# A change to a kernel

A Trainium2 kernel in Tile. Each change is traced through the code before it is run; then its result is given, and at the end why.

## The inputs

From the reference program:

~~~python
D_MODEL = 2048
BATCH = 1
SEQ = 256
DEPTH = 1
D_MIX = D_MODEL
D_NSA = D_MIX // 2
D_CONV = D_MIX - D_NSA
HEAD_DIM = 64
N_HEADS = D_NSA // HEAD_DIM
N_KV = 4
HPG = N_HEADS // N_KV
CMP_LEN = 32
CMP_STRIDE = 16
CMP_HIDDEN = 256
SLC_LEN = 64
N_SLC_SEL = 16
WINDOW = 512
Q_BLOCK = 128
FORCE_BONUS = 1.0e4
CONV_WIDTH = 31
PEER_HEADS = 8
N_KEYS = 128
N_EXPERTS = N_KEYS * N_KEYS
PK_DIM = 256
PK_HALF = PK_DIM // 2
PK_TOPK = 16
PEER_BLOCK = 128
Q_COLS = N_HEADS * HEAD_DIM
KV_COLS = 6 * N_KV * HEAD_DIM
GATE_COLS = 3 * N_HEADS
CONV_COLS = 2 * D_CONV
D_IN = Q_COLS + KV_COLS + GATE_COLS + CONV_COLS
LN_EPS = 1e-5
DN_ALPHA = (2 * DEPTH) ** 0.25
DN_BETA = (8 * DEPTH) ** -0.25
kernel_name = "hybrid_nsa_conformer_peer_block"
_drawn_inputs = setup_inputs
def setup_inputs(seed: int = 0) -> dict:
    key = jax.random.key(seed)
    ks = jax.random.split(key, 24)
    f32 = jnp.float32
    L = DEPTH
    def nrm(k, shape, scale):
        return jax.random.normal(k, shape, f32) * scale
    return {
        "x": nrm(ks[0], (BATCH, SEQ, D_MODEL), 1.0),
        "w_in": nrm(ks[1], (L, D_MODEL, D_IN), D_MODEL ** -0.5),
        "cmp_pos_k": nrm(ks[2], (L, CMP_LEN, HEAD_DIM), 0.1),
        "cmp_w1_k": nrm(ks[3], (L, CMP_LEN * HEAD_DIM, CMP_HIDDEN), (CMP_LEN * HEAD_DIM) ** -0.5),
        "cmp_w2_k": nrm(ks[4], (L, CMP_HIDDEN, HEAD_DIM), CMP_HIDDEN ** -0.5),
        "cmp_pos_v": nrm(ks[5], (L, CMP_LEN, HEAD_DIM), 0.1),
        "cmp_w1_v": nrm(ks[6], (L, CMP_LEN * HEAD_DIM, CMP_HIDDEN), (CMP_LEN * HEAD_DIM) ** -0.5),
        "cmp_w2_v": nrm(ks[7], (L, CMP_HIDDEN, HEAD_DIM), CMP_HIDDEN ** -0.5),
        "dw_w": nrm(ks[8], (L, CONV_WIDTH, D_CONV), CONV_WIDTH ** -0.5),
        "dw_b": nrm(ks[9], (L, D_CONV), 0.02),
        "conv_ln_g": 1.0 + nrm(ks[10], (L, D_CONV), 0.02),
        "conv_ln_b": nrm(ks[11], (L, D_CONV), 0.02),
        "w_out": nrm(ks[12], (L, D_MIX, D_MODEL), D_MIX ** -0.5 * DN_BETA),
        "ln1_g": 1.0 + nrm(ks[13], (L, D_MODEL), 0.02),
        "ln1_b": nrm(ks[14], (L, D_MODEL), 0.02),
        "peer_wq": nrm(ks[15], (L, D_MODEL, PEER_HEADS * PK_DIM), D_MODEL ** -0.5),
        "peer_keys": nrm(ks[16], (L, PEER_HEADS, 2, N_KEYS, PK_HALF), PK_HALF ** -0.5),
        "peer_u": nrm(ks[17], (L, N_EXPERTS, D_MODEL), D_MODEL ** -0.5),
        "peer_v": nrm(ks[18], (L, N_EXPERTS, D_MODEL), DN_BETA * PEER_HEADS ** -0.5),
        "ln2_g": 1.0 + nrm(ks[19], (L, D_MODEL), 0.02),
        "ln2_b": nrm(ks[20], (L, D_MODEL), 0.02),
    }
def setup_inputs(seed=0):
    import zlib
    import numpy as np
    out = dict(_drawn_inputs(seed))
    spreads = {}
    factors = {'cmp_pos_k': 181.481,
     'cmp_w1_k': 12.275,
     'cmp_pos_v': 16.786,
     'dw_b': 4.576,
     'conv_ln_g': 19.225,
     'conv_ln_b': 38.232,
     'ln2_g': 24.559,
     'ln2_b': 24.294,
     'cmp_w2_k': 4.532}
    for name, (base, spread) in spreads.items():
        noise = np.random.default_rng([zlib.crc32(name.encode()), seed]).standard_normal(out[name].shape)
        drawn = base * np.exp(spread * noise) if base else spread * noise
        out[name] = __import__('jax').numpy.asarray(drawn.astype(out[name].dtype))
    for name, factor in factors.items():
        out[name] = (out[name] * factor).astype(out[name].dtype)
    return out
~~~

## The kernel

This version passes the check below. Parts that the changes do not touch are left out, as marked.

~~~python
from contextlib import ExitStack
from itertools import count
import concourse.bass as bass
import concourse.tile as tile
from concourse import mybir
from concourse.masks import make_identity
from concourse._compat import with_exitstack
F32 = mybir.dt.float32
F32R = mybir.dt.float32r
BF = mybir.dt.bfloat16
I32 = mybir.dt.int32
U32 = mybir.dt.uint32
AF = mybir.ActivationFunctionType
OP = mybir.AluOpType
AX = mybir.AxisListType
PSUM = bass.MemoryType.PSUM
DRAM = bass.MemoryType.DRAM
P = 128
T = 256
D = 2048
KD = D // P
H = 16
G = 4
HD = 64
NCMP = 15
CONV = 31
NCT = 8
PH = 8
TOPK = 16
EPS = 1e-5
ALPHA = 2.0 ** 0.25
NEG = -3.0e38
BIG = 1.0e33
# ... lines 34 to 40 stand in the diff
UK = UD // P
HC = D // 2
HK = HC // P
UV = 6 * P
BIGM = 2.0 ** 100
VC = D - GC
EGS = 40
WQBG = 5
GBUFS = 3
GMORE = 2
GAHEAD = 2
RAHEAD = 3
REARLY = 2
LATE = 58
PSS = 2
BDVE = 4
QP = 36
PACE = 1
WQ0 = 1
XPOOL = 1
WQDVE = 2
HLB = 4
UHB = 2
URB = 4
WARM = 8
WEND = 2.0
SWAP = 1
CATCH = 2
SLAST = 5
SA = 3
HOP = 0.2
DM = 1.5
AG = 0.0
QB = 4
KDV = 0
def weight_pieces():
    def halves(w, c0):
        return [(w, r, c0, 8, 256) for r in (0, 1024)]
    def quarters(w, rows, c0, n):
        return [(w, r, c0, 4, n) for r in range(0, rows, 512)]
    out = []
    for i in range(4):
        out += halves("w_in", 2608 + 256 * i) + halves("w_in", 3632 + 256 * i)
    for c0 in (1024, 1280, 1536, 2048, 1792, 0):
        out += halves("w_in", c0)
    out += quarters("w_in", 2048, 2304, 304)
    for c0 in (256, 512, 768):
        out += halves("w_in", c0)
    out += [("w_out", 1024, cb * 256, 8, 256) for cb in range(8)]
    for cb in (2, 3, 0, 1):
        out += quarters("w_out", 1024, cb * 512, 512)
    for h in range(PH):
        out += halves("peer_wq", h * 256)
    return out
WEIGHTS = weight_pieces()
SMALLS = {"vec": 24, "taps": 248, "pos_k": 16, "pos_v": 16, "w2_k": 128, "w2_v": 128}
FIXED = {"dm": 512, "bc": 480, "vd": 1}
def columns(table):
    at, out = 0, {}
    for name, n in table.items():
        out[name] = slice(at, at + n)
        at += n
    return out, at
@with_exitstack
def tile_hybrid_block(
    ctx: ExitStack,
    tc: tile.TileContext,
    x, x_cols, w_pieces, w1s_, smalls, marks, fixed, quads, ln1_g, ln1_b, keys, u_dense, u_rows, v_dense, v_rows_, ln2_g, ln2_b, out,
    dbg=None, stop=None,
):
    nc = tc.nc
    x = x[0]
    out = out[0]
    dbg = dbg or {}
    def dump(name, ap):
        if name in dbg:
            nc.sync.dma_start(dbg[name], ap)
    def flat3(t, a, b):
        return t[:, : a * b].rearrange("p (a b) -> p a b", b=b)
    const = ctx.enter_context(tc.tile_pool(name="const", bufs=1))
    dram = ctx.enter_context(tc.tile_pool(name="dram", bufs=1, space=DRAM))
    pb = ctx.enter_context(tc.tile_pool(name="pb", bufs=1, side="right"))
    keep = ctx.enter_context(ExitStack())
    slota = keep.enter_context(tc.tile_pool(name="slota", bufs=1, side="right"))
    front = ctx.enter_context(ExitStack())
    slots = front.enter_context(tc.tile_pool(name="slots", bufs=1))
    stream = front.enter_context(tc.tile_pool(name="stream", bufs=2))
    aset = ctx.enter_context(ExitStack())
    pa = aset.enter_context(tc.tile_pool(name="pa", bufs=1, side="right"))
    wk = aset.enter_context(tc.tile_pool(name="wk", bufs=2, side="right"))
    apsum = ctx.enter_context(ExitStack())
    psa = apsum.enter_context(tc.tile_pool(name="psa", bufs=1, space=PSUM))
    psb = apsum.enter_context(tc.tile_pool(name="psb", bufs=PSS, space=PSUM))
    cpsum = ctx.enter_context(ExitStack())
    psc = cpsum.enter_context(tc.tile_pool(name="psc", bufs=1, space=PSUM, side="right"))
# ... lines 136 to 144 left out
    raws, parts = {}, {}
# ... lines 146 to 158 left out
    def spawn(name, gen):
        streams.append([clock, gen, name])
# ... lines 161 to 201 left out
    def add_piece(which, r0, c0, kn, n, dve, subs, done=None, need=None):
        i = len(pieces)
        assert WEIGHTS[i] == (which, r0, c0, kn, n)
        pieces.append((w_pieces[i * P:(i + 1) * P, :kn * n], kn, n, dve, subs, done, need))
    def load_to(i):
        nonlocal loaded
        while loaded <= min(i, len(pieces) - 1):
            if loaded in raws:
# ... lines 210 to 216 left out
            raws[loaded] = raw
            loaded += 1
    def high_to(u):
        nonlocal cut
        while cut <= min(u, 2 * len(pieces) - 1):
# ... lines 222 to 229 left out
            nc.scalar.activation(hi[:, :m], raws[i][:, s * m:s * m + m], AF.Copy)
            highs.append((cut, hi, ac(m)))
            cut += 1
    def low_to(u):
        while highs and highs[0][0] <= u:
# ... lines 235 to 238 left out
            src = raws[i][:, s * m:s * m + m]
# ... lines 240 to 288 left out
    def chunk(t, k, s=slice(None)):
        k0 = t[0].shape[1]
        return t[0][:, k, s] if k < k0 else t[1][:, k - k0, s]
    def chunks(t, k, n, s):
        k0 = t[0].shape[1]
        return t[0][:, k:k + n, s] if k < k0 else t[1][:, k - k0:k - k0 + n, s]
    def add_cols(w, c0, t, name, dve, done):
        box = []
        def part(half, sub, ct, pair):
            def fn(hi, lo):
                if not box:
                    box.append(flat3(acc_tile(name), 2, 256))
                th, tl = t
                cs = slice(ct * P, ct * P + P)
                for kk in (2 * pair, 2 * pair + 1):
# ... lines 304 to 307 left out
        for half in range(2):
            subs = [[part(half, sub, ct, pair) for ct in range(2) for pair in range(2)]
# ... lines 310 to 313 left out
    def add_rows(w, rows, cols, n, lhs, name, dve, done, need=None):
# ... lines 315 to 319 left out
        def part(q, sub, tt, pair):
            def fn(hi, lo):
# ... lines 322 to 326 left out
                for kk in range(g * pair, g * pair + g):
# ... lines 328 to 332 left out
        for q in range(np_):
            subs = [[part(q, sub, tt, pair) for tt in range(2) for pair in range(kn // 2 // g)]
                    for sub in range(2)]
            r0 = rows[q * kn] * P
            add_piece(w, r0, cols, kn, n, dve, subs,
# ... lines 338 to 404 left out
    def conv_norm(conv):
# ... lines 406 to 416 left out
        for i in range(4):
            c2 = conv[:, 2 * i:2 * i + 2]
            nc.vector.tensor_tensor(c2, c2, mb, op=OP.subtract)
            sq.append(wk.tile([P, 576], F32, name=f"sq{i}", tag="u", bufs=4)[:, :2 * T])
# ... lines 421 to 433 left out
        nc.scalar.activation(rstd, var[:, :T], AF.Sqrt, bias=epst, scale=1.0)
# ... lines 435 to 441 left out
        for i in range(5):
            if i < 4:
                c2 = conv[:, 2 * i:2 * i + 2]
                nc.vector.tensor_tensor(c2, c2, rb, op=OP.mult)
                for ct in (2 * i, 2 * i + 1):
                    nc.scalar.activation(conv[:, ct], conv[:, ct], AF.Silu,
                                         bias=vecs[:, 16 + ct:17 + ct], scale=vecs[:, 8 + ct:9 + ct])
                cs = slice(8 + 2 * i, 10 + 2 * i)
                nc.scalar.activation(ch[:, cs], c2, AF.Copy)
                late.append((cs, c2, ac(1024, dv(512), 3)))
# ... lines 452 to 568 left out
    def query_in(qb):
        def done(a):
            qTs[qb] = wk.tile([P, 2, T], F32, name=f"qT{qb}", tag="qT", bufs=QB)
            nc.scalar.activation(qTs[qb], a, AF.Copy, scale=HD ** -0.5)
# ... lines 573 to 577 left out
    def late_loads():
# ... lines 579 to 583 left out
        raw = raws[first_wq] = slota.tile([P, UK * T], F32, name="wq0raw", tag="t_h")[:, :2048]
        nc.sync.dma_start(raw, pieces[first_wq][0])
    def attend():
# ... lines 587 to 591 left out
        cTs, live, pos, ctime = {}, {}, {}, {}
# ... lines 593 to 598 left out
        def compressed(g):
# ... lines 600 to 624 left out
            def scale():
                nc.vector.tensor_reduce(sm[:, 1], cs, axis=AX.X, op=OP.add)
                nc.vector.reciprocal(sm[:, 1], sm[:, 1])
                nc.vector.tensor_tensor(sm[:, 1], sm[:, 1], gates[:, :, g * 4:g * 4 + 4, 0], op=OP.mult)
                nc.vector.tensor_tensor(cs, cs, spread(sm[:, 1]), op=OP.mult)
                return dv(400, 0, 4)
# ... lines 631 to 646 left out
            yield scale()
# ... lines 648 to 673 left out
        def powers(u, ready):
# ... lines 675 to 680 left out
            return ac(sc.shape[-1] * 4, ready, 6)
# ... lines 682 to 704 left out
        def combine(u):
# ... lines 706 to 721 left out
            if tt == 1:
                mixed.append((g * 2 + hp_, pos[0], t))
# ... lines 724 to 732 left out
        side = None
# ... lines 734 to 745 left out
        def beside():
            nonlocal side
            if side and next(side, None) is None:
                side = None
        for u in range(n + 2):
# ... lines 751 to 768 left out
            if u % per == per - 1 and u < n - 1:
                yield from wait(f"q{u // per + 1}")
                yield box["qt"]
                assert side is None
                side = compressed(u // per + 1)
# ... lines 774 to 779 left out
        assert side is None
# ... lines 781 to 815 left out
    if True:
# ... lines 817 to 830 left out
        for c in range(8):
            split_x(2 * c, 2 * c + 2)
            (i, r), (u, s) = divmod(c, 4), divmod(c, 2)
            if s == 0:
                firsts.append([stream.tile([P, 1024], F32R, name=f"{n}{i}_{u % 2}", tag=n, bufs=HLB)
                               for n in ("hi", "lo")])
            hi, lo = (t[:, s * 512:s * 512 + 512] for t in firsts[u])
            src = raws[i][:, r * 512:r * 512 + 512]
# ... lines 839 to 860 left out
    zk = front.enter_context(tc.tile_pool(name="zk", bufs=1, reuse_waits="tile"))
    upool = ctx.enter_context(ExitStack())
    ga = upool.enter_context(tc.tile_pool(name="ga", bufs=GBUFS, reuse_waits="tile", side="right"))
# ... lines 864 to 866 left out
    zz = zz_.enter_context(tc.tile_pool(name="zz", bufs=1, reuse_waits="tile"))
# ... lines 868 to 880 left out
    tk = tks.enter_context(tc.tile_pool(name="tk", bufs=2, reuse_waits="tile", side="right"))
# ... lines 882 to 914 left out
    def route_steps(h, tt, banked=False):
        v12, f12 = v12s[:, tt, h], f12s[:, tt, h]
        i1p, efp = i1[:, tt, h], None
        if banked:
# ... lines 919 to 921 left out
            first = other[:, :TOPK]
            nc.scalar.activation(first, v12[:, 0], AF.Copy)
            i1p, efp = (bank[:, i * TOPK:(i + 1) * TOPK] for i in range(2))
            yield
        else:
            first = v12[:, 0]
            cand = tk.tile(bshape, F32, name=f"cand{h}{tt}", tag="cand", bufs=1)
        nc.vector.tensor_tensor(cand, along(first), across(v12[:, 1]), op=OP.add)
# ... lines 930 to 985 left out
    def gather(i, last=False):
        tt, c = pairs[i]
        ring = next(r for r in (rings[:1] if last else rings[::-1]) if r[2] < r[1])
        ring[2] += 1
        gather_to(i, (ring[0] or ga).tile([P, UG], F32, name=f"gu{tt}_{c}", tag="gu"), ring)
    def gather_to(i, gt, ring):
        tt, c = pairs[i]
        gts[i] = gt, ring
# ... lines 994 to 996 left out
    def dot(i):
        tt, c = pairs[i]
        assert yrow["tt"] in (None, tt)
        gt, ring = gts.pop(i)
        ring[2] -= 1
# ... lines 1002 to 1015 left out
        for tt in range(2):
# ... lines 1017 to 1064 left out
        for tt in range(2):
            mixed_one(cb, tt, acc[tt])
    def early_split():
        for u in range(2 * first_wq, 2 * first_wq + 2):
            i, s = divmod(u, 2)
            src = raws[i][:, s * 1024:s * 1024 + 1024]
# ... lines 1071 to 1085 left out
    def y_stats(tt):
        nc.scalar.activation(rs[:, tt:tt + 1], mv[:, tt, 1:2], AF.Sqrt, bias=epst, scale=1.0)
# ... lines 1088 to 1100 left out
    def y_shift(cb, tt, n=1):
# ... lines 1102 to 1107 left out
    def y_norm(cb):
# ... lines 1109 to 1113 left out
        for tt in range(2):
            nc.scalar.activation(zts[cb, tt], y_part(cb, tt), AF.Identity, bias=nmu[:, tt:tt + 1],
                                 scale=rs[:, tt:tt + 1])
# ... lines 1117 to 1121 left out
    def y_turn(cb, tt, low=True, tag="S"):
# ... lines 1123 to 1129 left out
        at = min(max(UK - cb * 4, 0), 4)
# ... lines 1131 to 1141 left out
    if True:
# ... lines 1143 to 1152 left out
        for tt in range(2):
# ... lines 1154 to 1178 left out
        lows.append(y_turn(0, 1, False, "T"))
# ... lines 1180 to 1190 left out
        for tt in range(2):
# ... lines 1192 to 1222 left out
        psy = yps.enter_context(tc.tile_pool(name="psy", bufs=1, space=PSUM, side="right", reuse_waits="tile"))
# ... lines 1224 to 1235 left out
        for h in range(1, PH):
            for half in range(2):
# ... lines 1238 to 1247 left out
                if half == 1:
                    shortlist(h - 1, scores.pop(h - 1))
                    budget -= 4.2
                    if h - 1 < REARLY:
                        st = route_steps(h - 1, 0, True)
                        soft.extend([(0.9, lambda st=st: next(st, None))] + [(0.75, lambda st=st: next(st, None))] * 8)
                        soft.append((0.0, lambda h=h: indexed.append(h - 1)))
# ... lines 1255 to 1259 left out
                if (h, half) == (3, 0):
                    zz_.close()
                    pu = us_.enter_context(tc.tile_pool(name="pu", bufs=2, reuse_waits="tile", side="right"))
# ... lines 1263 to 1275 left out
        for tt, s in four:
            nc.scalar.activation(last[tt, s], sp[:, tt * 2 + s], AF.Copy)
    apsum.close()
    psu = ups.enter_context(tc.tile_pool(name="psu", bufs=2, space=PSUM, reuse_waits="tile"))
    front.close()
    def fetch(tt):
        yrow["held"] = ga.tile([P, UG], F32, name=f"yrow{tt}", tag="gu")
# ... lines 1283 to 1290 left out
    wp = wpool.enter_context(tc.tile_pool(name="wp", bufs=1, reuse_waits="tile"))
    W = wp.tile([P, T, P], F32, name="W")
    gbs = ctx.enter_context(ExitStack())
    rings.append([gbs.enter_context(tc.tile_pool(name="gb", bufs=GMORE, reuse_waits="tile")), GMORE, 0])
# ... lines 1295 to 1309 left out
    first = issued
    rest = 2 * P - first
    ending = first + rest - LATE + GAHEAD - 6
# ... lines 1313 to 1342 left out
        for tt in range(2):
# ... lines 1344 to 1349 left out
        for tt in range(2):
# ... lines 1351 to 1359 left out
        tt, b = divmod(q, 32)
# ... lines 1361 to 1364 left out
        tt, b = divmod(q, 32)
# ... lines 1366 to 1372 left out
        tt, b = divmod(q, 32)
# ... lines 1374 to 1384 left out
    if True:
        for j in range(P):
# ... lines 1387 to 1390 left out
            upto = min(first + (rest - LATE) * (j + 1) // P + GAHEAD, 2 * P)
# ... lines 1392 to 1407 left out
        rings.pop()
    manual.close()
    dump("gs", gs)
    gbs.close()
    us_.close()
    assert yrow["tt"] == 1
    more = [t[:, i * UG:i * UG + UG]
            for t in [slota.tile([P, UK * T], F32, name=f"more{n}", tag=f"t_{n}") for n in "hl"]
            for i in range(UK * T // UG)]
    yx = more.pop()
    spare = list(more)
    xs = ctx.enter_context(ExitStack())
    px = xs.enter_context(tc.tile_pool(name="px", bufs=2, reuse_waits="tile"))
    gxs = ctx.enter_context(ExitStack())
    gx = gxs.enter_context(tc.tile_pool(name="gx", bufs=1, reuse_waits="tile"))
    spare.extend(gx.tile([P, UG], F32, name=f"gx{n}") for n in range(4))
    def to_cols(src, name, bank=5):
        pt = bank if not isinstance(bank, int) else banks[bank]
        nc.tensor.transpose(pt[:, :P], src, ident)
        return pt[:, :P]
    pts, xps = {}, {}
    def ext_hot(q, pair=False, first=0):
        hp, r = (banks[first + q % 2], (RT, RH)[q % 2]) if pair else (banks[2], RT)
        nc.tensor.matmul(hp, lhsT=taps[r], rhs=bts[q // NB][r, :, q % NB], start=True, stop=True)
        return hp
    def ext_relu(q, hp, pair=False):
        pts[q] = flat3(slots_[q % 4 if pair else q % 3], 4, P)
        nc.scalar.activation(pts[q], flat3(hp, 4, P), AF.Relu, bias=1.0)
    def ext_mask(q, pair=False):
        xps[q], r = (banks[2 + q % 4], (RX, R1)[q % 2]) if pair else (banks[3 + q % 2], RX)
        nc.tensor.matmul(xps[q], lhsT=frow["ext", q // NB][r, q % NB], rhs=quad[r], start=True, stop=False)
    def ext(q):
        hot, wq_ = pts.pop(q), group(W, q)
        for j in range(4):
            nc.tensor.matmul(xps[q][:, j * P:(j + 1) * P], lhsT=hot[:, j], rhs=wq_[:, j],
                             start=False, stop=j == 3)
    def ext_max(q):
        nc.vector.tensor_reduce(group(ha, q), flat3(xps.pop(q), 4, P), axis=AX.X, op=OP.max)
    hvts = {}
    def weight_sums(tt):
        hp = to_cols(hv[:, tt], f"hvT{tt}", more_banks[1] if tt else 5)
        ht = ha[:, tt * P:tt * P + P]
        nc.vector.tensor_tensor(ht, ht, hp, op=OP.add)
    def weight_gelu(tt):
        ht = ha[:, tt * P:tt * P + P]
        nc.scalar.activation(ht, ht, AF.Gelu_apprx_tanh)
    def weight_gates(tt):
        ts = slice(tt * P, tt * P + P)
        nc.vector.tensor_tensor(wT[:, ts], ha[:, ts], gT[:, ts], op=OP.mult)
    def weight_rows(tt):
        nc.scalar.activation(wv[:, tt], to_cols(wT[:, tt * P:(tt + 1) * P], f"wvT{tt}",
                                                more_banks[0] if tt else 5), AF.Copy)
    ohs, oas, pos = {}, {}, {}
    def sc_hot(m, pair=False):
        o = 2 * (m % 2) if pair else 0
        for n, (which, r) in enumerate(((1, R2), (0, RX)) if o else ((1, R1), (0, R0))):
            nc.tensor.matmul(banks[o + n], lhsT=frow["sc", m // NB][r, m % NB], rhs=quad[r],
                             start=True, stop=True)
        pos[m] = banks[o], banks[o + 1]
    def sc_relu(m, pair=False):
        ohs[m] = slots_[m % 4 if pair else 3 + m % 2]
        nc.scalar.activation(ohs[m], pos[m][0], AF.Relu, bias=1.0)
    def sc_val(m, pair=False):
        oas[m] = flat3((slots_[5], *more_slots, slots_[4], slots_[6])[m % 4] if pair else slots_[5 + m % 2], 4, P)
        ww, pp = group(wT, m), pos.pop(m)[1]
        wb = ww.rearrange("p (j o) -> p j o", o=1).to_broadcast([P, 4, P])
        nc.vector.scalar_tensor_tensor(oas[m], flat3(pp, 4, P), 0.0, wb, op0=OP.is_equal, op1=OP.mult)
    def sc(m, pair=False):
        sp = (banks[4:6] + more_banks)[m % 4] if pair else banks[5]
        oh, oa = ohs.pop(m), oas.pop(m)
        for j in range(4):
            nc.tensor.matmul(sp[:, j * P:(j + 1) * P], lhsT=oh[:, j * P:(j + 1) * P], rhs=oa[:, j],
                             start=True, stop=True)
        return sp
    def sc_keep(m, sp, vector=False):
        if vector:
            nc.vector.tensor_copy(group(W, m), flat3(sp, 4, P))
        else:
            nc.scalar.activation(group(W, m), flat3(sp, 4, P), AF.Copy)
    psv = ctx.enter_context(ExitStack())
# ... lines 1488 to 1495 stand in the diff
        pool, bufs = (vps[1], GVX) if turn % (GVB // GVX + 1) == 1 else (vr_, GVB)
        gvs[j, tt] = pool.tile([P, GC], F32, name=f"gv{j}_{tt}", tag="gv", bufs=bufs)
        nc.gpsimd.indirect_dma_start(
            out=gvs[j, tt], out_offset=None, in_=v_rows_,
            in_offset=bass.IndirectOffsetOnAxis(ap=fl(e4, tt)[:, j:j + 1], axis=0))
    def v_sum(j, tt, engine):
        engine.scalar_tensor_tensor(pg[:, tt], gvs.pop((j, tt)), wv[:, tt, j:j + 1], pg[:, tt],
                                    op0=OP.mult, op1=OP.add)
    def v_rest(j):
        if j >= P - 3:
            return []
        if j in AHEAD:
            return [(j, 1)] + [LATER[i] for i in LATER if i == j]
        return [(j, tt) for tt in range(2)]
    def v_load(j):
        v_raw(j)
        for pair in v_rest(j):
            v_fetch(*pair)
    nb = len(blocks)
    halves_ = {}
    def v_rows(p, tt):
        if p not in halves_:
            halves_[p] = [vps[p % 2].tile([P, T, 2], F32R, name=f"w{x}{p}", tag=f"w{x}") for x in "hl"]
        s = slice(0, T) if tt is None else slice(tt * P, tt * P + P)
        wh, wl = (t[:, s] for t in halves_[p])
        src = W[:, s, 2 * p:2 * p + 2]
        nc.scalar.activation(wh, src, AF.Copy)
        nc.vector.tensor_tensor(wl, src, wh.bitcast(F32), op=OP.subtract)
    def v_cols(j, s, early=False):
        src, vhl = raws[j], parts.setdefault(j, [])
        if not vhl:
            vhl.extend(vps[j % 2].tile([P, VC], F32R, name=f"v{x}{j}", tag=f"v{x}") for x in "hl")
        vh, vl = (t[:, s] for t in vhl)
        if early:
            nc.gpsimd.tensor_copy(vh, src[:, s])
        else:
            nc.scalar.activation(vh, src[:, s], AF.Copy)
        whole = s == slice(0, VC)
        for e, c in ((nc.vector, slice(0, 1024)), (nc.gpsimd, slice(1024, VC))) if whole else \
                ((nc.gpsimd if early else nc.vector, s),):
            vh, vl = (t[:, c] for t in vhl)
            e.tensor_tensor(vl, src[:, c], vh.bitcast(F32), op=OP.subtract)
    def v_split(j):
        if j % 2 == 0:
            v_rows(j // 2, None)
        v_cols(j, slice(0, VC))
    def ahead_jobs():
        def get(k):
            return lambda: v_fetch(AHEAD[k], 0)
        def scale(k):
            j = AHEAD[k]
            return lambda: nc.scalar.activation(gvs[j, 0], gvs[j, 0], AF.Copy, scale=wv[:, 0, j:j + 1])
        def add(k):
            return lambda: nc.gpsimd.tensor_tensor(gacc[:, 0], gacc[:, 0], gvs.pop((AHEAD[k], 0)), op=OP.add)
        def cols(b):
            return lambda: v_cols(0, slice(*blocks[b]), True)
        def first(j, tt):
# ... lines 1553 to 1563 stand in the diff
        u_keep(P - 1)
    ups.close()
    psx = xs.enter_context(tc.tile_pool(name="psx", bufs=1, space=PSUM, reuse_waits="tile"))
    banks = [psx.tile([P, 512], F32, name=f"bank{i}") for i in range(6)]
    slots_ = [px.tile([P, 512], F32, name=f"slot{i}", bufs=1) for i in range(7)]
    more_banks, more_slots = [], []
    late = []
    def x_dot(q):
        nonlocal done
        i, done = done, done + 1
        gt, ring = gts[i]
        owed["n"] += i0 <= i < 2 * P - 4 and i % 3 == XPOOL
        if owed["n"] and i0 <= i and not NQ // 2 <= q < NQ // 2 + 3:
            owed["n"] -= 1
            nc.gpsimd.tensor_tensor(gt, gt, yx, op=OP.mult)
            late.append((q, i))
            return
        dot(i)
        spare.append(ga.tile([P, UG], F32, name=f"spare{i}", tag="gu") if i < i0 else gt)
    def x_sum():
        _, i = late.pop(0)
        tt, c = pairs[i]
        gt = gts.pop(i)[0]
        nc.scalar.activation(gt, gt, AF.Copy, accum_out=hv[:, tt, c:c + 1])
        spare.append(gt)
    def x_dots(q, n):
        nonlocal issued
        while late and late[0][0] <= q - 4:
            x_sum()
        while done < n:
            while done == issued:
                if not spare:
                    x_sum()
                gather_to(issued, spare.pop(0), [None, 0, 0])
                issued += 1
            x_dot(q)
        while spare and issued < 2 * P:
            gather_to(issued, spare.pop(0), [None, 0, 0])
            issued += 1
    manual = ctx.enter_context(ExitStack())
    manual.enter_context(tc.manual_schedule())
    if True:
        for q, hp in enumerate([ext_hot(q, True, 4) for q in range(2)]):
            ext_relu(q, hp, True)
        u_left = 2 * P - done
        i0, d0, owed = issued, done, {"n": 0}
        def due(q):
            pace = q + 1 + PACE * max(0, q - LAG)
            return min(2 * P, d0 + -(-u_left * pace // (NQ - 1 + PACE * (NQ - 2 - LAG))))
        def loads(q):
            m = q - LAG
            if q == 0 or (q % NB == 2 and q + 6 < NQ):
                hot_load(q + (4 if q == 0 else 6))
            if q % NB == 0 and q + NB < NQ:
                feat_load("ext", q + NB, *(((0, 0), (RX, R1)) if q + NB < QP else ((0,), (RX,))))
            if q == 0:
                nc.sync.dma_start(yx, y_dram[:, 1, UD:])
            if m + 12 >= 0 and (m + 12) % NB == 0 and m + 12 < NQ:
                feat_load("sc", m + 12, *(((1, 0, 1, 0), (R1, R0, R2, RX)) if m + 12 + NB > NQ - QP
                                         else ((1, 0), (R1, R0))))
        for q in range(0, QP, 2):
            loads(q)
            loads(q + 1)
            hps_ = [ext_hot(p, True) for p in (q + 2, q + 3)]
            for p in (q, q + 1):
                ext_mask(p, True)
            if q:
                ext_max(q - 2)
                ext_max(q - 1)
            if q == NQ // 2 + 2:
                weight_gates(0)
            for p, hp in zip((q + 2, q + 3), hps_):
                ext_relu(p, hp, True)
            for p in (q, q + 1):
                ext(p)
                x_dots(p, due(p))
            if q == NQ // 2:
                weight_sums(0)
                weight_gelu(0)
        for q in range(QP, NQ + 1):
            m = q - LAG
            loads(q)
            if q < NQ:
                sc_hot(m + 1)
                sc_relu(m + 1)
            else:
                more_slots = [px.tile([P, 4 * NB * P], BF, name="slot7", tag="bt").bitcast(F32)[:, :512]]
                for p in (m + 1, m + 2):
                    sc_hot(p, True)
                    sc_relu(p, True)
            for p in range(q - 2 if q == QP else q - 1, q):
                ext_max(p)
            if q + 2 < NQ:
                ext_relu(q + 2, ext_hot(q + 2))
            if q < NQ:
                sc_val(m + 1)
                ext_mask(q)
                ext(q)
                x_dots(q, due(q))
            else:
                sp = sc(m)
                for p in (m + 1, m + 2):
                    sc_val(p, True)
                while done < 2 * P:
                    x_dot(q)
                while late:
                    x_sum()
                yps.close()
                psp2 = xs.enter_context(tc.tile_pool(name="psp2", bufs=1, space=PSUM, side="right",
                                                     reuse_waits="tile"))
                more_banks = [psp2.tile([P, 512], F32, name=f"bank{i}") for i in (6, 7)]
                weight_sums(1)
            if m >= 0:
                sc_keep(m, sc(m) if q < NQ else sp)
            if q == NQ:
                weight_gelu(1)
        for m in range(NQ - QP, NQ, 2):
            loads(m + LAG)
            loads(m + LAG + 1)
            nxt = [p for p in (m + 2, m + 3) if p < NQ]
            for p in nxt:
                sc_hot(p, True)
            if m == NQ - QP:
                weight_gates(1)
            for p in nxt:
                sc_relu(p, True)
            for p in nxt:
                sc_val(p, True)
            sps = [sc(p, True) for p in (m, m + 1)]
            for p, sp in zip((m, m + 1), sps):
                sc_keep(p, sp, p % 2 == 1)
            if m == NQ - QP + 2:
                weight_rows(0)
            if m == NQ - 12:
                v_raw(2)
                v_rows(0, 0)
            if m == NQ - QP + 4:
                jobs = ahead_jobs()
            if m > NQ - QP + 2:
                for job in jobs.pop(0):
                    job()
            if m == NQ - QP + 4:
                weight_rows(1)
            if m == NQ - QP + 2:
                gxs.close()
# ... lines 1709 to 1715 stand in the diff
                v_raw(0)
                v_raw(1)
    dump("wv", wv)
    xs.close()
    if stop == "u":
        dump("hv", hv)
        if "H" in dbg:
            nc.sync.dma_start(dbg["H"], W)
        return
# ... lines 1725 to 1730 stand in the diff
    for tt in range(2):
        acc[tt].append(both[:, tt])
    pg = psv_.tile([P, 2, GC], F32, name="pg", tag="pg")
    def v_gather(j):
        for pair in v_rest(j):
            v_sum(*pair, nc.vector)
    def v_part(j, tt, b, stop=False):
        (wh, wl), vhl = halves_[j // 2], parts[j]
        (a, e), s = blocks[b], slice(tt * P, tt * P + P)
        mm3(acc[tt][b], wh[:, s, j % 2], wl[:, s, j % 2], vhl[0][:, a:e], vhl[1][:, a:e],
            j == 0 and not (tt and b == nb - 1), stop)
    def v_use(j, tts=range(2)):
        for b in range(nb):
# ... lines 1744 to 1750 stand in the diff
    nm = vp_.tile([P, 2], F32, name="nm2", bufs=1)
    scaled = vp_.tile([P, P], F32, name="scaled", bufs=1)
    g0 = vp_.tile([P, VC], F32, name="ln2g", bufs=1)
    z2 = []
    if True:
        v_rows(0, 1)
        for j in range(P):
            if j == 1:
                v_split(2)
                v_gather(0)
            if j == 0:
                for tt in range(2):
                    nc.scalar.activation(pg[:, tt], gacc[:, tt], AF.Copy)
            elif j + 2 < P:
                v_load(j + 2)
            elif len(z2) < 2:
                tt = len(z2)
                if tt == 0:
                    b0 = [ring(f"ln2b{i}", "gv", [P, GC]) for i in range(nb + 2)]
                    gcol = [g0[:, a:e] for a, e in blocks] + [b0[nb + 1]]
# ... lines 1771 to 1777 stand in the diff
            if j == P - 2:
                for s in blocks:
                    v_cols(j + 1, slice(*s))
            elif j + 1 < P and j != 1:
                v_split(j + 1)
            if j:
                v_gather(j)
            if j == 1:
                nc.scalar.activation(scaled, ident, AF.Copy, scale=ALPHA)
            if j == P - 3:
                for tt in range(2):
                    for i in range(2):
                        nc.vector.bn_stats(stat[:, tt, nb + i], pg[:, tt, i * GC // 2:(i + 1) * GC // 2])
            if j == 0:
                v_use(j, (0,))
                v_use(j, (1,))
            elif j < P - 2:
                v_use(j)
        for b, (a, e) in enumerate(blocks):
            nc.sync.dma_start(bcol[b], ln2_b[:, GC + a:GC + e].to_broadcast([P, e - a]))
        def residual(b):
            a, e = blocks[b]
            nc.tensor.matmul(acc[1][b], lhsT=scaled, rhs=z2[1][:, a:e], start=False, stop=False)
        for j in (P - 2, P - 1):
            for b in range(nb):
                v_part(j, 0, b, j == P - 1 and b < nb - 1)
        residual(nb - 1)
        for j in (P - 2, P - 1):
            v_part(j, 1, nb - 1, j == P - 1)
        for b in range(nb - 1):
            residual(b)
        for j in (P - 2, P - 1):
            for b in range(nb - 1):
                v_part(j, 1, b, j == P - 1)
        zb = [acc[tt] + [pg[:, tt]] for tt in range(2)]
        zs = [[z2[tt][:, a:e] for a, e in blocks] + [gacc[:, tt]] for tt in range(2)]
        def moments(tt, between):
            nc.vector.bn_aggr(mv[:, tt], stat[:, tt].rearrange("p a b -> p (a b)"))
            nc.scalar.activation(rs[:, tt:tt + 1], mv[:, tt, 1:2], AF.Sqrt, bias=epst, scale=1.0)
            center(tt, between)
            nc.vector.reciprocal(rs[:, tt:tt + 1], rs[:, tt:tt + 1])
            nc.vector.tensor_scalar(nm[:, tt:tt + 1], rs[:, tt:tt + 1], mv[:, tt, 0:1], -1.0,
                                    op0=OP.mult, op1=OP.mult)
        def aside(tt, b):
            nc.scalar.activation(zs[tt][b], zb[tt][b], AF.Identity, bias=nm[:, tt:tt + 1], scale=rs[:, tt:tt + 1])
            nc.gpsimd.tensor_tensor(zs[tt][b], zs[tt][b], gcol[b], op=OP.mult)
            nc.gpsimd.tensor_tensor(zs[tt][b], zs[tt][b], bcol[b], op=OP.add)
        def center(tt, b):
            nc.vector.scalar_tensor_tensor(zb[tt][b], zb[tt][b], mv[:, tt, 0:1], gcol[b],
                                           op0=OP.subtract, op1=OP.mult)
        def shift(tt, b):
            nc.vector.scalar_tensor_tensor(zs[tt][b], zb[tt][b], rs[:, tt:tt + 1], bcol[b],
                                           op0=OP.mult, op1=OP.add)
        def stats(tt, b):
            nc.vector.bn_stats(stat[:, tt, b], acc[tt][b])
        def send(tt, b):
            a, e = (GC + blocks[b][0], GC + blocks[b][1]) if b < nb else (0, GC)
            nc.sync.dma_start(out[tt * P:(tt + 1) * P, a:e], zs[tt][b])
        for b in range(nb):
            nc.vector.scalar_tensor_tensor(acc[0][b], zs[0][b], ALPHA, acc[0][b], op0=OP.mult, op1=OP.add)
            if b:
                stats(0, b - 1)
        stats(0, nb - 1)
        moments(0, 0)
        for b in (nb, 2):
            aside(0, b)
        center(0, 1)
        shift(0, 0)
        stats(1, 0)
        shift(0, 1)
        stats(1, 1)
        stats(1, 2)
        moments(1, 0)
        aside(1, nb)
        center(1, 1)
        shift(1, 0)
        center(1, 2)
        shift(1, 1)
        shift(1, 2)
        for tt, b in ((0, 0), (0, 1), (0, nb), (1, 0), (0, 2), (1, 1), (1, 2), (1, nb)):
            send(tt, b)
    manual.close()
    psv.close()
    wpool.close()
_INS = ["x", "x_cols", "w_pieces", "cmp_w1", "smalls", "marks", "fixed", "quads", "ln1_g", "ln1_b",
        "peer_keys", "u_dense", "u_rows", "v_dense", "v_rows", "ln2_g", "ln2_b"]
_OUTS = [((1, T, D), "float32")]
def laid_out(np, given):
    import ml_dtypes
    def by_rows(a):
        return a.reshape(-1, P, a.shape[-1]).transpose(1, 0, 2).reshape(P, -1)
    out = dict(given)
    out["x_cols"] = by_rows(given["x"][0].T)
    pieces = np.zeros((len(WEIGHTS), P, 2048), np.float32)
    for i, (name, r, c, kn, n) in enumerate(WEIGHTS):
        pieces[i, :, :kn * n] = by_rows(given[name][0][r:r + kn * P, c:c + n])
    out["w_pieces"] = pieces.reshape(-1, 2048)
    u = given["peer_u"][0]
# ... lines 1876 to 1882 stand in the diff
    small += [given[f"cmp_pos_{x}"][0].reshape(16, P).T for x in "kv"]
    small += [by_rows(given[f"cmp_w2_{x}"][0]) for x in "kv"]
    out["smalls"] = np.concatenate(small, axis=1)
    f = np.float32
    p = np.arange(P)
    out["marks"] = np.concatenate([np.eye(P), np.tile(p, (P, 1))], axis=1).astype(f)
    q = p[:, None, None] + P * np.arange(2)[:, None]
    di, dc = q - np.arange(T), q - 31 - 16 * np.arange(NCMP)
    dm, dc = (d.astype(f) + (d < 0) * f(BIG) for d in (di, dc))
    slopes = np.array([-(2.0 ** (-8.0 * (h + 1) / H)) for h in range(H)], f)
    bc = dc[:, :, None, :].astype(f) * slopes[:, None]
    out["fixed"] = np.concatenate([a.reshape(P, -1) for a in (dm, bc, (p >= 31)[:, None])], axis=1).astype(f)
    base = np.stack([p * p // 128 * 128, p * p % 128, -2 * p, 0 * p + 1, 0 * p + 1]).astype(f)
    lines = np.zeros((P, 512 + P), f)
    for r in (0, 32, 64, 96):
        for j in range(4):
            lines[r + j:r + 20:4, j * P:(j + 1) * P] = -base
    for r in (32, 96):
        lines[r:r + 5, 512:] = -base
    out["quads"] = lines.astype(ml_dtypes.bfloat16)
    return out
def kernel(**inputs):
    import numpy as _np
    import concourse.bacc as _bacc
    import concourse.tile as _tile
    from concourse import mybir as _mybir
    from concourse.bass_utils import run_bass_kernel_spmd as _run
    nc = _bacc.Bacc("TRN2", target_bir_lowering=False, num_devices=1,
                    dynamic_dma_scratch_size=4096)
    arrays, args = {}, []
    inputs = laid_out(_np, inputs)
    for name in _INS:
        a = _np.ascontiguousarray(inputs[name])
        arrays[f"in_{name}_dram"] = a
        args.append(nc.dram_tensor(f"in_{name}_dram", a.shape, _mybir.dt.from_np(a.dtype),
                                   kind="ExternalInput").ap())
    for i, (shape, dtype) in enumerate(_OUTS):
        dt = _mybir.dt.from_np(_np.dtype(dtype))
        args.append(nc.dram_tensor(f"out_{i}_dram", shape, dt, kind="ExternalOutput").ap())
    with _tile.TileContext(nc) as tc:
        tile_hybrid_block(tc, *args)
    r = _run(nc, [arrays], core_ids=[0])
    return r.results[0]["out_0_dram"]
~~~

## The check

Each version is built for the chip and then run in the instruction-level simulator with its race detector on. The run must end, and the outputs must be finite and agree with the reference within bounds. A version can fail by a data race, a semaphore race, a deadlock, NaN or inf, wrong values, a read of memory that it has not written, or a refusal by the build. The simulator fills memory that was never written with NaN and refuses most reads of bytes that still belong to an earlier tile. Tile gives a tile its slot at its first write; tiles of one tag take their slots in the order in which the code first writes them, while other ready work may be reordered; a deadlock over slots is found when the kernel is built.

## Change 1, to the kernel above

~~~diff
--- before.py
+++ after.py
@@ -34,7 +34,7 @@
 GC = 768
 AHEAD = (*range(9, 100, 12), 126)
 LATER = {9: (125, 0), 33: (126, 1), 45: (127, 0), 69: (125, 1), 93: (127, 1)}
-GVB = 6
+GVB = 5
 GVX = 2
 UG = 896
 UD = D - UG
@@ -1488,8 +1488,10 @@
     blocks = [(a, min(a + 512, VC)) for a in range(0, VC, 512)]
     raws, parts = {}, {}
     def v_raw(j):
-        raws[j] = vr_.tile([P, VC], F32, name=f"vr{j}", tag="vr", bufs=3)
-        nc.sync.dma_start(raws[j], v_dense[j * P:(j + 1) * P])
+        if j % 2 == 0:
+            pair = vr_.tile([P, 2 * VC], F32, name=f"vr{j}", tag="vr", bufs=2)
+            raws[j], raws[j + 1] = pair[:, :VC], pair[:, VC:]
+            nc.sync.dma_start(pair, v_dense[j // 2 * P:(j // 2 + 1) * P])
     gvs, gv_turns = {}, count()
     def v_fetch(j, tt):
         turn = next(gv_turns) if len(vps) > 1 else 0
@@ -1553,11 +1555,11 @@
             return lambda: v_fetch(j, tt)
         def base(tt):
             return lambda: nc.scalar.activation(gacc[:, tt], gacc[:, tt], AF.Copy, scale=ALPHA)
-        return [(get(0), get(1), get(2)), (get(3), get(4)), (base(0), scale(0), get(5)),
-                (scale(1), add(0), cols(0)), (scale(2), add(1), get(6)), (base(1), add(2), cols(1)),
+        return [(get(0), get(1), get(2)), (get(3), get(4)), (base(0), scale(0)),
+                (scale(1), add(0), get(5), cols(0)), (scale(2), add(1), get(6)), (base(1), add(2), cols(1)),
                 (scale(3), get(7)), (scale(4), add(3), cols(2)), (scale(5), add(4), get(8)),
                 (scale(6), add(5), first(0, 0)), (scale(7), add(6), first(0, 1)), (add(7), first(1, 0)),
-                (scale(8), first(1, 1)), (add(8), first(2, 0)), (first(2, 1),), ()]
+                (scale(8), first(1, 1)), (add(8), first(2, 0)), (), ()]
     NQ = T // 4
     LAG = QP + 1
     with tc.manual_schedule():
@@ -1709,7 +1711,7 @@
                 tks.close()
                 upool.close()
                 keep.close()
-                vr_ = psv.enter_context(tc.tile_pool(name="vr", bufs=3, reuse_waits="tile", side="right"))
+                vr_ = psv.enter_context(tc.tile_pool(name="vr", bufs=2, reuse_waits="tile", side="right"))
                 vps = [psv.enter_context(tc.tile_pool(name="vp0", bufs=1, reuse_waits="tile", side="right"))]
                 gacc = vps[0].tile([P, 2, GC], F32, name="gacc")
                 nc.sync.dma_start(gacc, y_dram[:, :, :GC])
@@ -1725,6 +1727,7 @@
     psv_ = psv.enter_context(tc.tile_pool(name="psv", bufs=1, space=PSUM, reuse_waits="tile"))
     vp_ = psv.enter_context(tc.tile_pool(name="vp1", bufs=1, reuse_waits="tile", side="right"))
     vps.append(vp_)
+    v_fetch(2, 1)
     acc = [[psv_.tile([P, 512], F32, name=f"f{tt}{b}", tag=f"f{tt}{b}") for b in range(nb - 1)]
            for tt in range(2)]
     both = flat3(psv_.tile([P, 512], F32, name="fboth", tag="fboth"), 2, VC - blocks[-1][0])
@@ -1744,7 +1747,7 @@
             for tt in tts:
                 v_part(j, tt, b)
     def ring(name, tag, shape):
-        return vr_.tile(shape, F32, name=name, tag=tag, bufs=3 if tag == "vr" else GVB)
+        return vr_.tile(shape, F32, name=name, tag=tag, bufs=2 if tag == "vr" else GVB)
     stat = vp_.tile([P, 2, nb + 2, 6], F32, name="stat2", bufs=1)
     mv = vp_.tile([P, 2, 2], F32, name="mv2", bufs=1)
     rs = vp_.tile([P, 2], F32, name="rs2", bufs=1)
@@ -1771,7 +1774,9 @@
                     bcol = [b0[b][:, :e - a] for b, (a, e) in enumerate(blocks)] + [b0[nb]]
                     nc.sync.dma_start(gcol[nb], ln2_g[:, :GC].to_broadcast([P, GC]))
                     nc.sync.dma_start(bcol[nb], ln2_b[:, :GC].to_broadcast([P, GC]))
-                z2.append(ring(f"z2{tt}", "vr", [P, VC]))
+                if tt == 0:
+                    z2s = ring("z2", "vr", [P, 2 * VC])
+                z2.append(z2s[:, tt * VC:(tt + 1) * VC])
                 nc.sync.dma_start(z2[tt], y_dram[:, tt, GC:])
             if j == 81:
                 nc.sync.dma_start(g0, ln2_g[:, GC:].to_broadcast([P, VC]))
@@ -1876,7 +1881,8 @@
     out["u_dense"] = u[:, :UD].reshape(P, P, UK, P).transpose(0, 3, 2, 1).reshape(P * P, UD)
     out["u_rows"] = u[:, UD:]
     v = given["peer_v"][0]
-    out["v_dense"], out["v_rows"] = v[:, GC:], v[:, :GC]
+    out["v_dense"] = v[:, GC:].reshape(P // 2, 2, P, VC).transpose(0, 2, 1, 3).reshape(-1, 2 * VC)
+    out["v_rows"] = v[:, :GC]
     out["cmp_w1"] = np.concatenate([by_rows(given[f"cmp_w1_{x}"][0]) for x in "kv"])
     small = [by_rows(given[name][0][:, None]) for name in ("dw_b", "conv_ln_g", "conv_ln_b")]
     small.append(by_rows(np.ascontiguousarray(given["dw_w"][0].T)))
~~~

### Trace

**1. Hunks in order.**
- `GVB = 6` becomes 5: `gv` slots in `vr_`, and the modulus `GVB // GVX + 1`.
- `v_raw`: one `[P, 2 * VC]` tile per even j, tag `vr`, two slots; an odd j does nothing.
- `ahead_jobs`: `get(5)` moves after `add(0)`; `first(2, 1)` leaves the list.
- The pool `vr` has bufs 2.
- `v_fetch(2, 1)` now follows `vps.append(vp_)`.
- `ring`: bufs 2 for `vr`.
- `z2` becomes two halves of one `vr` tile.
- `v_dense` on the host becomes rows of pairs.

**2. Host layout against the load.** GC = 768, so VC = 1280. `v[:, GC:]` is (16384, 1280). It is reshaped to (64, 2, 128, 1280), transposed to (64, 128, 2, 1280), then flattened to (8192, 2560). Row 128p + r therefore holds expert rows 256p + r and 256p + 128 + r side by side. The load takes rows `j // 2 * P` to `(j // 2 + 1) * P`, and `pair[:, :VC]` is block j while `pair[:, VC:]` is block j + 1. For j = 126 the rows are 8064 to 8192, the end of the array. The DRAM tensor takes its shape from the array. Values and shapes match.

**3. Is every `raws[j]` present before `v_cols` reads it?** `v_raw(0)` sets 0 and 1, and `v_raw(1)` does nothing. `v_raw(2)` at m = 52 sets 2 and 3. In the main loop `v_load(3)` at j = 1 loads nothing, `v_load(4)` at j = 2 sets 4 and 5, and `v_load(126)` at j = 124 sets 126 and 127. The `v_split(j + 1)` calls read 5 at j = 4 and 126 at j = 125, and the final `v_cols` reads 127 at j = 126. Each read follows its load.

**4. Do two `vr` slots suffice?** Pair 0 takes slot 0 and pair 2 slot 1. Pair 4, first written at j = 2, needs the readers of blocks 0 and 1: `cols(0..2)` among the jobs, and `v_split(1)` at j = 0. Pair 6 at j = 4 needs `v_split(2)` at j = 1 and `v_split(3)` at j = 2. In general pair j is loaded at j − 2, after `v_split(j - 3)` at j − 4. `z2` at j = 126 takes the slot of pair 124, whose last reader is `v_split(125)` at j = 124. Pair 126 keeps the other slot. At j = 127 `z2s` still exists and the second DMA fills its upper half. `residual` and `zs` read only 1280 columns of each half. No slot is short.

**5. `gv` in the jobs, with five slots.** There are sixteen pops, m = 32 to 62, and the new list has sixteen entries. Fetches 0 to 4 fill the slots. `get(5)` needs `add(0)`, before it in the same tuple; both are on gpsimd, so this order matters and it holds. `get(6)` follows `add(1)`; `get(7)` follows `add(2)` of the previous tuple; `get(8)` follows `add(3)`; `first(0, 0)` follows `add(4)`; `first(0, 1)` follows `add(5)`; `first(1, 0)` follows `add(6)`; `first(1, 1)` follows `add(7)`; `first(2, 0)` follows `add(8)` in its own tuple. Every `scale(k)` still precedes `add(k)` and follows `get(k)`. At the end (0,0), (0,1), (1,0), (1,1) and (2,0) hold all five.

**6. Where does the moved `v_fetch(2, 1)` land?** Now `len(vps) > 1`, so `turn` is 0. The modulus is 5 // 2 + 1 = 3, and 0 % 3 is not 1, so the pool is `vr_`, not the empty `vps[1]`. All five slots are held, so it needs (0,0) released, and its reader `v_sum(0, 0)` stands later, in `v_gather(0)` at j = 1. Is this a cycle?

The gpsimd queue stops at this fetch. Behind it stands the gpsimd part of `v_cols(1)`, columns 1024 to 1280. What must Vector do before `v_sum(0, 0)`? It runs `v_rows(0, 1)`, columns 0 to 1024 of `v_cols(1)`, `v_rows(1)`, and its share of `v_cols(2)`. The first three use W, pair 0 and fresh tiles of `vps[1]` or the existing `halves_[0]`. `v_cols(2)` takes the `vps[0]` tiles of block 0, whose readers are the matmuls of `v_use(0)`. Those need `parts[0]`, made among the jobs by gpsimd work ahead of the fetch, and both halves of `halves_[0]`. They do not need `parts[1]`. `pg` needs the ScalarE copy of `gacc`, whose last gpsimd write is `add(8)`, also ahead. (0,0) itself was fetched ahead.

So Vector reaches `v_sum(0, 0)` without anything behind the stalled fetch, and the fetch then proceeds. There is no engine cycle. The printed lines do not show how the manual schedule treats a release that stands later in the code; an order kept per engine is enough.

**7. The `gv` rotation after that.** At j = 1 (3,0) is turn 1 in `vps[1]`, and (3,1) is turn 2 on the slot of (0,1), freed by `v_gather(0)` just before. At j = 2 (4,0) takes (1,0), gathered at j = 1, and (4,1) takes the second `vps[1]` slot. At j = 3 (5,0) takes (1,1) and (5,1) takes (2,0), gathered at j = 2. At j = 4 (6,0) reuses (3,0), and (6,1) reuses (2,1). The `vps[1]` reuse distance is six turns, reaching load j − 1 or earlier at iteration j; `vr_` reuse is seven or eight turns. Blocks 21, 57 and 81 give one turn only, which makes the reused load older. `LATER` pairs are summed with their host block.

**8. The last `gv` use.** nb is 3, so `ring` makes nb + 2 = 5 tiles, equal to five slots. The last gathers are for j = 124, before j = 126. All five fit together.

**9. Space and legality.** `vr` grows from 15360 to 20480 bytes and `gv` shrinks by 3072, net +2048 per partition. `const`, `pb` and `px` are partly left out, so the total cannot be formed. The DMAs have 128 partitions, and the half offset of 5120 bytes meets the operand alignment in the Trainium skill's SBUF page. New reads are slices with the old shapes, so engine rules are unaffected.

**10. Weighing.** No certain fault appears. The riskiest new access is `v_fetch(2, 1)` into the slot of (0,0), closed by `v_sum(*pair, nc.vector)` inside `v_gather(0)`, whose inputs never wait on later gpsimd work. The remaining doubt is a build refusal or deadlock over that forward release, then the 2048 bytes. The forecast is that the version passes.

Verdict before the run: it passes the check (chance of passing: 69 in 100).

### Result

The version passed the check. It also gave the right result on a Trainium2 chip.

## Why change 1 passed

A near version deadlocked:

~~~text
DeadlockException: Deadlock detected!
Tile gv69_0_13394 (needed by I-13397, InstDMACopy from kernel.py::1500) is waiting for a slot of tag 'gv' of pool 'vr' (bufs=5); all of that tag's slots are held by gv21_0_13333, gv33_0_13337, gv45_0_13361, gv57_0_13365, gv9_0_13329.
Tile vr4_13795 (needed by I-13796, InstDMACopy from kernel.py::1494) is waiting for a slot of tag 'vr' of pool 'vr' (bufs=2); all of that tag's slots are held by vr0_13304, vr2_13594.
If the tiles on a line above must be live at the same time, raise bufs= for their tag or give some of them another tag.
  line 1927, in kernel: with _tile.TileContext(nc) as tc:
~~~

From that version to this one:

~~~diff
--- before.py
+++ after.py
@@ -1556,9 +1556,9 @@
         def base(tt):
             return lambda: nc.scalar.activation(gacc[:, tt], gacc[:, tt], AF.Copy, scale=ALPHA)
-        return [(get(0), get(1), get(2)), (get(3), get(4)), (base(0), scale(0), get(5)),
-                (scale(1), add(0), cols(0)), (scale(2), add(1), get(6)), (base(1), add(2), cols(1)),
+        return [(get(0), get(1), get(2)), (get(3), get(4)), (base(0), scale(0)),
+                (scale(1), add(0), get(5), cols(0)), (scale(2), add(1), get(6)), (base(1), add(2), cols(1)),
                 (scale(3), get(7)), (scale(4), add(3), cols(2)), (scale(5), add(4), get(8)),
                 (scale(6), add(5), first(0, 0)), (scale(7), add(6), first(0, 1)), (add(7), first(1, 0)),
-                (scale(8), first(1, 1)), (add(8), first(2, 0)), (first(2, 1),), ()]
+                (scale(8), first(1, 1)), (add(8), first(2, 0)), (), ()]
     NQ = T // 4
     LAG = QP + 1
@@ -1728,4 +1728,5 @@
     vp_ = psv.enter_context(tc.tile_pool(name="vp1", bufs=1, reuse_waits="tile", side="right"))
     vps.append(vp_)
+    v_fetch(2, 1)
     acc = [[psv_.tile([P, 512], F32, name=f"f{tt}{b}", tag=f"f{tt}{b}") for b in range(nb - 1)]
            for tt in range(2)]
~~~

The risk is a gather queued on GpSimd ahead of the very add that frees its slot. Lowering `GVB` to 5 lets `get(0)` to `get(4)` fill tag `gv`. In the near version `(base(0), scale(0), get(5))` put the sixth fetch before `add(0)`. `add` and the gather are both `nc.gpsimd` instructions, so `add(0)`, which releases the first tile, stood behind a fetch waiting for that release.

The message shows this: gv69 waits while gv9, gv21, gv33, gv45 and gv57, the first five of `AHEAD`, hold all five slots. The wait of vr4 is likely a consequence: `cols(0)` to `cols(2)` read vr0 on GpSimd behind the stalled fetch.

Here `(scale(1), add(0), get(5), cols(0))` puts the release first. Later fetches likewise follow enough adds. With six slots in the starting kernel the old order was safe, because `get(5)` took the sixth.

`first(2, 1)` would have been a sixth live tile. It became `v_fetch(2, 1)` after `vps.append(vp_)`, and waits for `v_sum` of (0, 0) on Vector, which needs no later GpSimd work. The message does not show whether its old place would also deadlock (not run).

The rule comes from the message and code order.

The trace in hindsight. The forecast was right. Step 5 decided it: it counted five held slots and noted that `get(5)` needs `add(0)` ahead of it on GpSimd, the order whose reverse deadlocked. Step 6 closed the other risk, the late `v_fetch(2, 1)`. Recounted: 16 pops, 16 entries, nb = 3, five `ring` tiles, vr 15360 to 20480 bytes, gv 3072 less, net +2048, and turns 0 to 8 as stated. The result settles step 6's doubt about a release later in the code and step 9's unformed space total, both of which touched unprinted behaviour or left-out lines.

To carry over. When a change takes a slot from a tag whose gathers and releasing adds share one engine's queue, recount the live tiles at each fetch and check that the add freeing its slot is issued before it on that engine.
